# A change to a kernel

A Trainium2 kernel in raw Bass. Each change is traced through the code before it is run; then its result is given, and at the end why.

## The inputs

From the reference program:

~~~python
D_MODEL = 1024
BATCH = 1
SEQ = 512
DEPTH = 2
HEAD_DIM = 64
ATTN_Q_HEADS = D_MODEL // (2 * HEAD_DIM)
ATTN_KV_HEADS = max(1, ATTN_Q_HEADS // 4)
RET_HEADS = D_MODEL // (2 * HEAD_DIM)
ATTN_WIDTH = ATTN_Q_HEADS * HEAD_DIM
KV_WIDTH = ATTN_KV_HEADS * HEAD_DIM
RET_WIDTH = RET_HEADS * HEAD_DIM
MIX_WIDTH = ATTN_WIDTH + RET_WIDTH
IN_SPLITS = (ATTN_WIDTH,
             ATTN_WIDTH + KV_WIDTH,
             ATTN_WIDTH + 2 * KV_WIDTH,
             ATTN_WIDTH + 2 * KV_WIDTH + RET_WIDTH,
             ATTN_WIDTH + 2 * KV_WIDTH + 2 * RET_WIDTH,
             ATTN_WIDTH + 2 * KV_WIDTH + 3 * RET_WIDTH)
IN_WIDTH = ATTN_WIDTH + 2 * KV_WIDTH + 4 * RET_WIDTH
WINDOW = 128
ATTN_BLOCK = 128
RET_CHUNK = 128
ROPE_THETA = 10000.0
RET_THETA = 10000.0
D_FF = ((8 * D_MODEL // 3 + 127) // 128) * 128
LN_EPS = 1e-5
GN_EPS = 1e-6
DEEPNORM_ALPHA = (2 * DEPTH) ** 0.25
DEEPNORM_BETA = (8 * DEPTH) ** -0.25
DEPTH_2 = 1
N_META = 16
A_HEADS = 4
A_DK = 64
def setup_inputs(seed=0):
    out = dict(first_inputs(seed))
    for name, value in second_inputs(seed + 1).items():
        if name != "x":
            out[name + "_2"] = value
    return out
def setup_inputs(seed=0):
    import zlib
    import numpy as np
    out = dict(_drawn_inputs(seed))
    spreads = {}
    factors = {'attn_sinks': 8.0,
     'ffn1_norm_2': 4.47,
     'a_q_norm_2': 5.986,
     'a_k_norm_2': 6.563,
     'a_subln_2': 7.926,
     'b_kv_norm_2': 8.0,
     'b_q_norm_2': 8.0,
     'ffn2_norm_2': 8.0}
    for name, (base, spread) in spreads.items():
        noise = np.random.default_rng([zlib.crc32(name.encode()), seed]).standard_normal(out[name].shape)
        drawn = base * np.exp(spread * noise) if base else spread * noise
        out[name] = __import__('jax').numpy.asarray(drawn.astype(out[name].dtype))
    for name, factor in factors.items():
        out[name] = (out[name] * factor).astype(out[name].dtype)
    return out
~~~

## The kernel

This version passes the check below. Parts that the changes do not touch are left out, as marked.

~~~python
from contextlib import ExitStack
import numpy as np
import concourse.bass as bass
from concourse import mybir
F32 = mybir.dt.float32
F32R = mybir.dt.float32r
ALU = mybir.AluOpType
ACT = mybir.ActivationFunctionType
AX = mybir.AxisListType
P = 128
BIG = 1.0e30
SEQ = 512
META = 16
LEN = META + SEQ
TOK = slice(META, LEN)
MET = slice(0, META)
MID = META + SEQ // 2
HALF = LEN // 2
D = 1024
KT = D // P
DEPTH = 2
D_FF = 2816
FT = D_FF // P
# ... lines 24 to 41 left out
RAW_SLOTS = 4
SPLIT_SLOTS = 4
AHEAD = 3
GROUP = 3
WARM = 12
# ... lines 47 to 53 stand in the diff
TIMES_1 = {'turned': [0.38, 0, 0, 0.65, 0, 0.01, 0.1, 0, 0.07, 0.57, 0.17, 0.69, 0.17],
 'v_made': [2.53, 0.62, 0.26, 0.86, 1.58],
 'items': [6.34, 7.14, 8.68, 9.64, 12.97, 13.72, 16.16, 17.1],
# ... lines 57 to 103 left out
class Signal:
    def __init__(self, sem, base, keys, by):
        self.sem, self.by, self.keys, self.told = sem, by, list(keys), 0
        self.value = {k: base + by * (i + 1) for i, k in enumerate(self.keys)}
    def at(self, key):
        return self.sem, self.value[key]
    def inc(self, key):
        assert self.keys[self.told] == key, (self.keys[self.told], key)
        self.told += 1
        return self.sem, self.by
class Own:
    def __init__(self, sem):
        self.sem, self.count = sem, 0
    def inc(self):
        self.count += 1
        return self.sem, 1
    def done(self):
        return self.sem, self.count
class Queue:
    def __init__(self, eng):
        self.eng, self.seen = eng, {}
    def wait_ge(self, sem, value):
        if self.seen.get(id(sem), 0) < value:
            self.seen[id(sem)] = value
            self.eng.wait_ge(sem, value)
def pieces(matrix, col_tile, tiles, first=0):
# ... lines 130 to 134 left out
        at = min(range(count + 1 - n), key=lambda a: (max(age[a:a + n]), a))
# ... lines 136 to 140 left out
    plan, first = [], {}
    def ffn(name, gate, up, down):
        first[name] = len(plan)
# ... lines 144 to 149 left out
        first[name] = len(plan)
# ... lines 151 to 168 left out
def slot_plan(plan, first):
    own = {}
# ... lines 171 to 176 left out
    slot, before, roles = {}, {}, {}
# ... lines 178 to 181 left out
        elif u not in combined:
            slot[u], before[u] = ring.pop(0)
            ring.append((slot[u], u))
        elif combined[u] not in roles:
# ... lines 186 to 199 left out
def build(nc, t):
    ctx = ExitStack()
    with ctx:
        sb = lambda name, shape, dt=F32: ctx.enter_context(nc.sbuf_tensor(name, shape, dt))
        pe, act, dve = Queue(nc.tensor), Queue(nc.scalar), Queue(nc.vector)
        pool, sp = Queue(nc.gpsimd), Queue(nc.sync)
        sems = {}
        def signal(name, keys, by=1):
            keys = list(keys)
            if name not in sems:
                sems[name] = [ctx.enter_context(nc.semaphore(name)), 0]
            sem, base = sems[name]
            sems[name][1] += by * len(keys)
            return Signal(sem, base, keys, by)
# ... lines 214 to 217 left out
            x_turned = peek.enter_context(nc.sbuf_tensor("x_turned", [P, KT, LEN], F32R))
        x = sb("x", [P, KT, LEN])
        x_hi = sb("x_hi", [P, KT, LEN], F32R)
        x_lo = sb("x_lo", [P, KT, LEN], F32R)
# ... lines 222 to 224 left out
        hid = [sb(f"hid{i}", [P, LEN]) for i in range(2)]
        z_sum = sb("z_sum", [P, LEN])
        neg_mean = sb("neg_mean", [P, LEN])
# ... lines 228 to 232 left out
        half = sb("half", [P, P])
# ... lines 234 to 237 left out
        psum = ctx.enter_context(nc.psum_tensor("psum", [P, 8, 512], F32))
# ... lines 239 to 248 left out
        def gain(name, k=0, n=1):
            return gains[:, gain_at[name] + k:gain_at[name] + k + n]
# ... lines 251 to 272 left out
        w_used = signal("w_used", [u for u in everything if u not in out_first + out_second
                                   and u not in combined])
# ... lines 275 to 318 left out
        def sp_load(until):
            while turn["sp"] <= min(until, len(plan) - 1):
                u = turn["sp"]
                turn["sp"] += 1
                matrix, m, k0, n = plan[u]
                r = u % RAW_SLOTS
                if u >= RAW_SLOTS:
                    last = u - RAW_SLOTS
                    sp.wait_ge(*(raw_read[last] if last in combined else w_low(last)))
                nc.sync.dma_start(
                    w_raw[r][:, 0:n * P],
                    t[matrix][m, :, k0 * P:(k0 + n) * P]).then_inc(*loaded[r].inc(u))
# ... lines 331 to 333 left out
        def pe_piece(u, outs, operand, first, final, ks=None):
            n, s = plan[u][3], slot[u]
            ks = range(n) if ks is None else ks
            for i in ks:
                w_h, w_l = w_hi[s][:, i * P:(i + 1) * P], w_lo[s][:, i * P:(i + 1) * P]
                hi, lo, hi_made, lo_made = operand(plan[u][2] + i)
# ... lines 340 to 351 left out
        def pe_out(u, i, k0, out, c, operand):
            s = slot[u]
            for j in range(KT // 2):
                at = (i * KT // 2 + j) * P
                w_h, w_l = w_hi[s][:, at:at + P], w_lo[s][:, at:at + P]
                hi, lo, hi_made, lo_made = operand(k0 + j)
# ... lines 358 to 365 left out
        def outs_of(bank, wide, cut=None, part=None):
# ... lines 367 to 377 left out
        def pe_group(u0, wide, banks, entry, tiles=GROUP, held=None):
            entry.pe_begin()
            late = range(GROUP, tiles)
            order = [(0, range(min(tiles, GROUP))), (1, range(min(tiles, GROUP))), (0, late),
                     (1, late)] + [(k, range(tiles)) for k in range(2, KT)]
            def pe_high(part, k, members):
                hi, lo, hi_made, lo_made = x_operand(entry, part)(k)
# ... lines 385 to 399 left out
            for i in range(tiles):
                pe.wait_ge(*w_low(u0 + i))
                for k in range(KT):
                    w_l = w_lo[slot[u0 + i]][:, k * P:(k + 1) * P]
                    for out, c in outs_of(banks[i], wide):
                        done = nc.tensor.matmul(out, w_l, x_hi[:, k, c], start=False,
# ... lines 406 to 414 stand in the diff
                self.h_hi, self.h_lo = h_hi, h_lo
# ... lines 416 to 424 stand in the diff
                for f in range(first, FT + 1):
                    order += [("m5", f)] if f < FT else []
                    order += [("m7", f - 1)] if f > first else []
                    order += [("m1", f), ("m2", f)] if f < FT else []
# ... lines 429 to 451 left out
                self.second_half = signal("c_second", fs)
                turned = [(j, n) for j in range(2) for n in ("n1", "t3", "n2", "t4")]
# ... lines 454 to 478 stand in the diff
                    return self.joined.at(("gate_a", FT - 1))
                if b in self.r_banks:
# ... lines 481 to 524 stand in the diff
            def dve_turned_low(self, j):
                for n in ("n1", "t3", "n2", "t4"):
                    hi, lo = self.turned_pair(n, j)
                    dve.wait_ge(*self.t_high.at((j, n)))
                    nc.vector.tensor_tensor(lo, self.turned_raw(n), hi.bitcast(F32),
                                            ALU.subtract).then_inc(*self.t_low.inc((j, n)))
            def pe_product(self, name, f):
                role, at, block, b = {
# ... lines 533 to 541 left out
                for k in range(HALF_K):
                    c = (at * HALF_K + k) * P
                    w_h, w_l = w_hi[s][:, c:c + P], w_lo[s][:, c:c + P]
                    if name in ("m1", "m2", "m3"):
                        i = k if name == "m1" else HALF_K + k
                        cols = self.b if name == "m3" else self.a
                        hi, lo = x_hi[:, i, cols], x_lo[:, i, cols]
                    else:
# ... lines 550 to 555 stand in the diff
                    nc.tensor.matmul(self.out(b), w_l, hi, start=False, stop=False,
                                     skip_group_check=True)
                    done = nc.tensor.matmul(self.out(b), w_h, lo, start=False,
                                            stop=k == HALF_K - 1, skip_group_check=True)
                done.then_inc(*self.product_made.inc((name, f)))
            def pe(self, fill):
                first, last = self.f0, FT - 1
                pe.wait_ge(*self.t_high.at((1, "t4")))
                pe.wait_ge(*self.t_low.at((1, "t4")))
                for f in range(first, FT + 1):
                    if f <= last:
                        pe.wait_ge(*(self.joined.at(("gate_b", f - 2)) if f >= first + 2
                                     else self.direct_left(self.r_bank(f))))
                        self.pe_product("m5", f)
                    if f > first:
                        pe.wait_ge(*self.copied.at(("p2", f - 1)))
                        self.pe_product("m7", f - 1)
                    if f <= last:
# ... lines 574 to 576 left out
                        pe.wait_ge(*(self.joined.at(("gate_a", f - 1)) if f > first
# ... lines 578 to 581 left out
                    if f > first:
                        pe.wait_ge(*self.joined.at(("up_b", f - 1)))
                        self.pe_product("m4", f - 1)
                    if f <= last:
                        pe.wait_ge(*self.copied.at(("p1", f)))
# ... lines 587 to 589 left out
            def block(self, name, f):
# ... lines 591 to 593 left out
                first, second = slice(0, SEQ), slice(SEQ, 2 * SEQ)
# ... lines 595 to 597 left out
                raw, c = {"s1": (self.sums["s1"], first), "s3": (up[:, first], second),
# ... lines 599 to 601 left out
            def act_high(self, name, f):
# ... lines 603 to 605 left out
                raw, hi, _ = self.block(name, f)
# ... lines 607 to 611 left out
                else:
                    u += name == "up"
                    act.wait_ge(*loaded[u % RAW_SLOTS].at(u))
                if f > self.f0:
                    act.wait_ge(*self.product_made.at((used_by, f - 1)))
                else:
                    act.wait_ge(*used(self.roles[role][1]))
                nc.scalar.copy(hi, raw).then_inc(*self.high.inc((name, f)))
# ... lines 620 to 630 stand in the diff
                        act.wait_ge(*self.joined.at(("gate_b", f - 1)))
                    out, b, made = self.part["p2"], self.p_bank(f), "m6"
                act.wait_ge(*self.product_made.at((made, f)))
                nc.scalar.copy(out, self.out(b)).then_inc(*self.copied.inc((name, f)))
# ... lines 635 to 644 stand in the diff
                    if first <= f <= last:
                        self.act_high("later", f)
                    elif f > last:
# ... lines 648 to 654 stand in the diff
                        self.act_high("s3", f)
                        self.act_copy("p1", f)
                    if f < last:
# ... lines 658 to 669 left out
            def dve_low(self, name, f):
                raw, hi, lo = self.block(name, f)
                dve.wait_ge(*self.high.at((name, f)))
                nc.vector.tensor_tensor(lo, raw, hi.bitcast(F32), ALU.subtract).then_inc(
                    *self.low.inc((name, f)))
            def dve_sum(self, name, f):
                gate, up = (w_raw[(self.u0 + 2 * f + i) % RAW_SLOTS] for i in range(2))
                first, second = slice(0, SEQ), slice(SEQ, 2 * SEQ)
                u = self.u0 + 2 * f
                if name == "s1":
                    dve.wait_ge(*loaded[(u + 1) % RAW_SLOTS].at(u + 1))
# ... lines 681 to 684 left out
                elif name == "s2":
                    dve.wait_ge(*loaded[u % RAW_SLOTS].at(u))
# ... lines 687 to 693 left out
            def dve_join(self, name, f):
                h = self.h[f % 2]
                if name == "gate_a":
                    dve.wait_ge(*self.product_made.at(("m2", f)))
                    dve.wait_ge(*self.copied.at(("p1", f)))
                    if f >= 2:
                        dve.wait_ge(*(self.h_low_pool if f - 2 >= self.f0 else
                                      self.h_low).at(f - 2))
                    nc.vector.tensor_tensor(h[:, self.a], self.out(self.q_bank), self.part["p1"],
                                            ALU.add).then_inc(*self.joined.inc((name, f)))
                elif name == "gate_b":
                    dve.wait_ge(*self.product_made.at(("m3", f)))
                    dve.wait_ge(*self.copied.at(("p2", f)))
                    nc.vector.tensor_tensor(
                        h[:, self.b], self.out(self.r_bank(f)), self.part["p2"],
                        ALU.add).then_inc(*self.joined.inc((name, f)))
# ... lines 710 to 719 stand in the diff
                dve.wait_ge(*self.product_made.at(("m4", f)))
                dve.wait_ge(*self.silu.at(f))
                nc.vector.scalar_tensor_tensor(
                    h, self.out(self.p_bank(f)), -1.0, h, ALU.mult,
                    ALU.mult).then_inc(*self.first_half.inc(f))
            def dve(self, hidden, hidden_low, u_down, prepared):
                first, last = self.f0, FT - 1
                for f in range(first - 1, FT + 1):
# ... lines 728 to 736 left out
                    if first <= f <= last:
                        self.dve_low("s3", f)
                    if f < last:
# ... lines 740 to 775 stand in the diff
                    nc.gpsimd.tensor_tensor(
                        x[:, k, TOK], x_hi[:, k, TOK].bitcast(F32), x_lo[:, k, TOK].bitcast(F32),
                        ALU.add).then_inc(*self.rebuilt.inc(k))
        def ffn(tag, u0, wide, entry, leave, group=GROUP, prepare=None, six=range(6)):
            n_up, width = 2 * FT, 2 if wide else 1
            u_down = u0 + n_up
            f0 = COMBINED.get(tag, FT)
            n_direct = 2 * f0
            def bank(i):
                if wide:
                    return (i % 3) * 2
                return six[i % 6] if i < n_up else (i - n_up) % 4
            cols = slice(0, LEN) if wide else TOK
            own = ExitStack()
            h_cols = LEN if wide else SEQ
            h_first = 0 if wide else META
# ... lines 792 to 802 stand in the diff
            h_low = signal("h_low", range(f0))
            h_low_pool = signal("h_low_pool", range(f0, FT))
            last_bank = (bank(n_up + KT - 1), 1 if wide else 5)
            view = halves if wide else (lambda tile: tile)
            product = two_halves if wide else (lambda b: psum[:, b, :])
            def reader(i):
# ... lines 809 to 812 left out
                if i < n_up:
                    return gated.at(i // 2)
                return leave.z.at(i - n_up)
# ... lines 816 to 823 stand in the diff
            def hidden(k):
                return h_hi[:, k, :], h_lo[:, k, :], h_high.at(k), (
# ... lines 826 to 833 stand in the diff
                    if prepare and i in (3, 6):
                        prepare.pe((i - 3) // 3)
                    pe_wait_banks(held(i))
                    pe_piece(u0 + i, outs_of(bank(i), wide), x_operand(entry, None),
                             True, True).then_inc(*w_used.inc(u0 + i))
                def down_piece(m, p):
                    if p == 0:
                        pe_wait_banks(held(n_up + m))
                    u = u_down + 3 * m + p
                    pe_piece(u, down_outs(outs_of(bank(n_up + m), wide)), hidden, p == 0,
                             p == 2).then_inc(*w_used.inc(u))
# ... lines 845 to 855 left out
                pe_wait_banks(held(n_up + KT - 1))
# ... lines 857 to 861 left out
                pe_wait_banks([] if wide else left[last_bank[1]])
# ... lines 863 to 866 left out
                done.then_inc(*w_used.inc(u))
# ... lines 868 to 872 left out
            def ffn_act():
                act_split(u0 + group)
                for s in range(n_direct):
# ... lines 876 to 881 left out
                    elif s % 2:
# ... lines 883 to 885 left out
                        nc.scalar.activation(view(hid[f % 2][:, cols]), product(bank(2 * f)),
                                             ACT.Silu).then_inc(*silu.inc(f))
# ... lines 888 to 902 left out
            def dve_hidden(f):
                dve.wait_ge(*silu.at(f))
                dve.wait_ge(*w_used.at(u0 + 2 * f + 1))
# ... lines 906 to 912 left out
                made.then_inc(*gated.inc(f))
            def dve_hidden_low(f):
                dve.wait_ge(*h_high.at(f))
                nc.vector.tensor_tensor(
                    h_lo[:, f, h_at], hid[f % 2][:, cols], h_hi[:, f, h_at].bitcast(F32),
                    ALU.subtract).then_inc(*h_low.inc(f))
            def ffn_dve():
                dve_split(u0 + group)
# ... lines 921 to 926 stand in the diff
                        half.dve_turned_low(s // 4)
                    if prepare and s == 4:
                        prepare.dve(0)
# ... lines 930 to 935 left out
                    if entry.late and s % 2:
                        dve.wait_ge(*w_used.at(u0 + 2 * f))
                        dve.wait_ge(*entry.inverse.at(1))
                        if f >= 2:
                            dve.wait_ge(*h_low.at(f - 2))
                        nc.vector.tensor_tensor(
                            view(hid[f % 2][:, cols]), product(bank(2 * f)),
                            view(z_sum[:, cols]), ALU.mult).then_inc(*rooted.inc(f))
# ... lines 944 to 946 left out
                for s in range(n_up, n_up + 3 * KT - 2):
# ... lines 948 to 952 left out
                    if s == n_up + 1 and not half:
                        dve_hidden_low(FT - 1)
# ... lines 955 to 961 stand in the diff
            leave.n_up, leave.bank = n_up, bank
            ffn_pe()
            ffn_act()
            ffn_dve()
            if prepare:
                prepare.pool()
# ... lines 968 to 973 stand in the diff
                    left[bank(n_up + m) + b] = [leave.z.at(m)]
            for part in (0, 1):
                left[last_bank[part]] = [leave.z.at((KT - 1, part))]
            own.close()
            leave.finish()
        class Norm:
            def __init__(self, tag, wide, u_next, ends=True, splits=True, in_parts=False):
                self.tag, self.wide, self.u_next = tag, wide, u_next
                self.cut = HALF if wide else MID
                self.parts = (0, 1)
                begin = 0 if wide else META
                self.cols = (slice(begin, self.cut), slice(self.cut, LEN))
                self.all = slice(begin, LEN)
                both = [(k, p) for p in (0, 1) for k in range(KT)]
                if in_parts:
                    self.z = signal("z", both)
                    self.sq = signal("sq", both)
                    self.sq_total = signal("sq_total", [key for key in both if 0 < key[0] < KT - 1])
                elif ends:
                    last = [(KT - 1, 0), (KT - 1, 1)]
                    self.half_down = signal("half_down", [0])
                    self.z = signal("z", [*range(KT - 1), *last])
                    self.sq = signal("sq", [*range(KT - 1), *last])
                    self.sq_total = signal("sq_total", range(1, KT - 1))
                self.summed = signal("summed", (0, 1))
                self.root = signal("root", (0, 1))
                self.inverse = signal("inverse", (0, 1))
                if not self.late:
                    self.scaled = signal("scaled", both)
                if splits:
                    self.high = signal("x_high", both)
                    self.low = signal("x_low", both)
            def n(self, part):
                return self.cols[part].stop - self.cols[part].start
            late = False
# ... lines 1009 to 1013 left out
            def hi(self, k, part):
                return self.high.at((k, part))
            def lo(self, k, part):
# ... lines 1017 to 1080 left out
        class LayerNorm(Norm):
            def __init__(self, tag, scale, g, b, eps_col, u_next, splits=True, in_parts=False):
                Norm.__init__(self, tag, False, u_next, True, splits, in_parts)
                self.scale, self.g, self.b, self.eps_col = scale, g, b, eps_col
                both = [(k, p) for p in (0, 1) for k in range(KT)]
                self.mean_summed = signal("mean_summed", [0])
                self.negated = signal("neg_mean", [0])
                self.mean2 = signal("mean2", (0, 1))
                self.variance = signal("variance", (0, 1))
                self.centred = signal("centred", both)
                self.moved = signal("x_moved", self.moved_keys())
            def moved_keys(self):
                return range(KT)
            def x_done(self, m):
                return self.moved.at(m)
# ... lines 1096 to 1233 left out
            def __init__(self, tag, g, b, u_next, x_done, splits=True):
                LayerNorm.__init__(self, tag, 2.0 * ALPHA, g, b, 2, u_next, splits)
                self.x_before = x_done
                self.total = signal("z_total", range(1, EARLY))
                self.shifted = signal("shifted", [*range(EARLY, KT), *range(EARLY)])
# ... lines 1239 to 1302 left out
            def __init__(self, tag, wide, g, u_next, x_done=None, scale=1.0, ends=True,
                         in_parts=False):
                Norm.__init__(self, tag, wide, u_next, ends, True, in_parts)
                self.g, self.x_before, self.scale = g, x_done, scale
                self.y = [hid[0], hid[1], neg_mean, square[0]]
            def x_done(self, m):
                return self.z.at(m) if m < KT - 1 else self.z.at((m, 1))
# ... lines 1310 to 1450 left out
            def __init__(self, tag, g, b, g2, u_next, x_done):
                FfnNorm.__init__(self, tag, g, b, u_next, x_done, False)
                both = [(k, p) for p in (0, 1) for k in range(KT)]
                self.second = SecondNorm(tag + "_rms", True, g2, u_next, ends=False)
                self.second.first = self
                self.sq2 = signal("sq2", both)
                self.total2 = signal("total2", [key for key in both if key[0]])
            def moved_keys(self):
                return [(k, p) for p in (0, 1) for k in range(KT)]
            def x_done(self, m):
                return self.moved.at((m, 1))
# ... lines 1462 to 1492 left out
                def out(*at):
                    for i in at:
                        self.act_out(*order[i])
# ... lines 1496 to 1615 left out
            def __init__(self, x_done):
                RmsNorm.__init__(self, "out", False, None, None, x_done, 0.5)
                self.stored = signal("stored", range(KT + 1), by=16)
# ... lines 1619 to 1636 left out
            def __init__(self, tag, g, b, u_next, u_out, x_done):
                LayerNorm.__init__(self, tag, ALPHA, g, b, 0, u_next, True, True)
                self.x_before, self.u_out, self.u_second = x_done, u_out, u_out + OUT_PAIRS
                both = [(k, p) for p in (0, 1) for k in range(KT)]
                self.z_first = signal("z_first", range(KT))
                self.total = signal("z_total", range(1, EARLY))
                self.shifted = signal("shifted", range(KT))
                self.left_sum = signal("left_sum", [key for key in both if 0 < key[0] < KT - 1])
# ... lines 1645 to 2453 left out
        class Mix2Norm(LateRoot):
            def __init__(self, tag, g, u_next, u_out, x_done):
                RmsNorm.__init__(self, tag, False, g, u_next, in_parts=True)
                self.u_out, self.u_second, self.first_before = u_out, u_out + OUT_PAIRS, x_done
                self.z_first = signal("z_first", range(KT))
            def x_done(self, m):
                return self.z.at((m, 1))
# ... lines 2461 to 2524 left out
                    self.pool_squares_part(part)
            def finish(self):
# ... lines 2527 to 2532 stand in the diff
            u_out = u0 + IN_TILES_2
            own = ExitStack()
            tensor = lambda name, shape, dt=F32: own.enter_context(
                nc.sbuf_tensor("b2_" + name, shape, dt))
# ... lines 2537 to 2583 left out
            kind = {**{j: ("q_i", j) for j in range(4)}, 4: ("k_i", 0), 5: ("w_i", 0),
# ... lines 2585 to 2589 left out
            wide = lambda tile: tile in kind and kind[tile][0] in wide_kinds
# ... lines 2591 to 2647 left out
            tile_bank, _ = bank_plan(tile_uses, 0, 4)
# ... lines 2649 to 3338 left out
            second = IN_TILES_2 + KT
# ... lines 3340 to 3357 left out
        x_loaded = [signal(f"x_loaded{k}", [k], by=16) for k in range(KT)]
# ... lines 3359 to 3366 left out
        class Start:
            parts, cut, late = (0,), None, False
# ... lines 3369 to 3372 left out
            def x_done(self, m):
                return start_low.at(m)
            def hi(self, k, part):
                return start_high.at(k)
            def lo(self, k, part):
# ... lines 3378 to 3429 left out
        entry = Start()
        for layer in range(DEPTH):
# ... lines 3432 to 3447 left out
            else:
                norm = BlockNorm(f"ln3_{layer}", f"ln3_g{layer}", f"ln3_b{layer}", "ffn1_norm",
                                 stage_first["b2_ffn1"], entry.x_done)
            ffn(f"ffn2_{layer}", stage_first[f"ffn2_{layer}"], False, entry, norm, WIDE_GROUP,
# ... lines 3452 to 3457 stand in the diff
        norm = Mix2Norm("ffn2_norm", "ffn2_norm", stage_first["b2_ffn2"],
                        stage_first["b2_mix"] + IN_TILES_2, entry.x_done)
# ... lines 3460 to 3467 left out
def half_features(tiles, order):
    n, _, k = tiles.shape
# ... lines 3470 to 3511 left out
    at, cols, n = {}, [], 0
    for name, v in parts.items():
        at[name] = (n, n + v.shape[1])
# ... lines 3515 to 3529 left out
def kernel(**inputs):
# ... lines 3531 to 3572 left out
    gain_at, cols = {}, []
# ... lines 3574 to 3593 left out
    arrays["flip"] = np.eye(P, dtype=np.float32)[::-1].copy()
    arrays["half"] = np.kron(np.eye(2, dtype=np.float32), np.ones((HD, HD), np.float32))
    arrays["rope"] = rotary_tables()
# ... lines 3597 to 3609 stand in the diff
    return np.ascontiguousarray(np.asarray(result).T)[None]
~~~

## The check

Each version is built for the chip and then run in the instruction-level simulator with its race detector on. The run must end, and the outputs must be finite and agree with the reference within bounds. A version can fail by a data race, a semaphore race, a deadlock, NaN or inf, wrong values, a read of memory that it has not written, or a refusal by the build. The simulator fills memory that was never written with NaN and refuses most reads of bytes that still belong to an earlier tile.

## Change 1, to the kernel above

~~~diff
--- before.py
+++ after.py
@@ -47,7 +47,7 @@
 WIDE_GROUP = 5
 PIECE = 8
 EARLY = 6
-COMBINED = {"ffn1_0": 4, "ffn2_0": 4, "ffn1_1": 4, "ffn2_1": 4}
+COMBINED = {"ffn1_0": 4, "ffn2_0": 4, "ffn1_1": 4, "ffn2_1": 4, "b2_ffn1": 4, "b2_ffn2": 4}
 HALF_K = KT // 2
 WIDTH = SEQ // 2
 OUT_PAIRS = KT // 2
@@ -406,9 +406,22 @@
                                                 stop=k == KT - 1, skip_group_check=True)
                 done.then_inc(*w_used.inc(u0 + i))
                 entry.pe_within(2, i)
+        def sp_store_x(u_next, done, cols):
+            sp_load(u_next + RAW_SLOTS - 1)
+            told = signal("x_stored", range(KT), by=16)
+            for k in range(KT):
+                sp.wait_ge(*done(k))
+                nc.sync.dma_start(t["x_kept"][k, :, cols], x[:, k, cols]).then_inc(*told.inc(k))
+            return told
         class Combined:
-            def __init__(self, tag, u0, f0, own, freed, bank, entry, h, silu, h_high, h_low,
-                         h_low_pool, h_hi, h_lo):
+            def __init__(self, tag, u0, f0, own, wide, freed, bank, entry, h, silu, h_high, h_low,
+                         h_low_pool, h_hi, h_lo, normed):
+                self.wide, self.normed = wide, normed
+                self.u_direct = u0 + 2 * f0 - 1
+                self.width = w = HALF if wide else WIDTH
+                self.a = slice(0, HALF) if wide else slice(META, MID)
+                self.b = slice(HALF, LEN) if wide else slice(MID, LEN)
+                self.cols = slice(self.a.start, LEN)
                 self.u0, self.f0, self.entry, self.h = u0, f0, entry, h
                 self.direct_free, self.direct_bank = freed, bank
                 self.silu, self.h_high, self.h_low, self.h_low_pool = silu, h_high, h_low, h_low_pool
@@ -416,9 +429,8 @@
                 self.roles = roles[tag]
                 tensor = lambda name, shape, dt: own.enter_context(
                     nc.sbuf_tensor(f"{name}_{tag}", shape, dt))
-                self.t_hi = tensor("t_hi", [P, 2, HALF_K, WIDTH], F32R)
-                self.t_lo = tensor("t_lo", [P, 2, HALF_K, WIDTH], F32R)
-                self.up_b = tensor("up_b", [P, WIDTH], F32)
+                self.t_hi = tensor("t_hi", [P, 2, HALF_K, w], F32R)
+                self.t_lo = tensor("t_lo", [P, 2, HALF_K, w], F32R)
                 fs = range(f0, FT)
                 first, last = f0, FT - 1
                 order = []
@@ -454,25 +466,35 @@
                 self.t_raw = signal("t_raw", turned)
                 self.t_high = signal("t_high", turned)
                 self.t_low = signal("t_low", turned)
-                self.rebuilt = signal("x_rebuilt", range(KT))
+                if entry.late:
+                    self.back = [signal(f"x_loaded{k}", [k], by=16) for k in range(KT)]
+                    self.x_before = lambda k: self.back[k].at(k)
+                    self.made = signal("x_normed", (0, 1, 4, 5, 2, 3, 6, 7))
+                    self.new_high = signal("x_new_high", ("a1", "a2", "b2"))
+                    self.new_low = signal("x_new_low", ("a1", "a2", "b2"))
+                else:
+                    self.rebuilt = signal("x_rebuilt", range(KT))
+                    self.x_before = self.rebuilt.at
                 for f in fs:
                     raw_read[u0 + 2 * f] = self.summed.at(("s3", f))
                     raw_read[u0 + 2 * f + 1] = self.low.at(("up", f))
                 for n in ("m2", "m3", "m7", "m4"):
                     half_used[tag, n, last] = self.product_made.at((n, last))
-                self.p_banks = [bank(i) for i in (2, 0, 1)]
-                self.q_bank, *self.r_banks = sorted(bank(i) for i in (3, 4, 5))
-                self.a, self.b = slice(META, MID), slice(MID, LEN)
+                if wide:
+                    self.p_banks, self.q_bank, self.r_banks = [0, 2, 3], 5, [4, 1]
+                else:
+                    self.p_banks = [bank(i) for i in (2, 0, 1)]
+                    self.q_bank, *self.r_banks = sorted(bank(i) for i in (3, 4, 5))
                 self.sums = {"s1": sq_sum[:, 0:SEQ], "s2": square[0][:, 0:SEQ],
                              "s4": square[1][:, 0:SEQ]}
-                self.part = {"r": (neg_mean[:, 0:WIDTH], neg_mean[:, HALF:HALF + WIDTH]),
-                             "p1": z_sum[:, 0:WIDTH], "p2": z_sum[:, HALF:HALF + WIDTH]}
+                self.part = {"r": (neg_mean[:, 0:w], neg_mean[:, HALF:HALF + w]),
+                             "p1": z_sum[:, 0:w], "p2": z_sum[:, HALF:HALF + w]}
             def p_bank(self, f):
                 return self.p_banks[(f - self.f0) % 3]
             def r_bank(self, f):
                 return self.r_banks[(f - self.f0) % 2]
             def out(self, b):
-                return psum[:, b, 0:WIDTH]
+                return psum[:, b, 0:self.width]
             def bank_left(self, b):
                 fs = range(self.f0, FT)
                 if b == self.q_bank:
@@ -481,44 +503,80 @@
                     return self.joined.at(("gate_b", [f for f in fs if self.r_bank(f) == b][-1]))
                 return self.first_half.at([f for f in fs if self.p_bank(f) == b][-1])
             def direct_left(self, b):
-                tile = [i for i in range(2 * self.f0) if self.direct_bank(i) == b][-1]
-                return self.direct_free(tile)
+                banks = lambda i: range(self.direct_bank(i),
+                                        self.direct_bank(i) + (2 if self.wide else 1))
+                return self.direct_free([i for i in range(2 * self.f0) if b in banks(i)][-1])
             def turned(self, name, k):
                 if name in ("n1", "n2"):
                     i = ("n1", "n2").index(name)
                     return self.t_hi[:, i, k, :], self.t_lo[:, i, k, :]
-                at, c = (0 if name == "t3" else HALF_K) + k // 2 * 2, META + k % 2 * WIDTH
-                return (x_turned[:, at, c:c + WIDTH], x_turned[:, at + 1, c:c + WIDTH])
+                at = (0 if name == "t3" else HALF_K) + k // 2 * 2
+                c = (self.a, self.b)[k % 2]
+                return x_turned[:, at, c], x_turned[:, at + 1, c]
             def turned_pair(self, name, j):
                 if name in ("n1", "n2"):
                     i = ("n1", "n2").index(name)
                     return (self.t_hi[:, i, 2 * j:2 * j + 2, :],
                             self.t_lo[:, i, 2 * j:2 * j + 2, :])
                 at = (0 if name == "t3" else HALF_K) + 2 * j
-                return tuple(x_turned[:, at + i, TOK].rearrange("p (k c) -> p k c", k=2)
+                return tuple(x_turned[:, at + i, self.cols].rearrange("p (k c) -> p k c", k=2)
                              for i in range(2))
             def turned_raw(self, name):
                 buf = {"n1": square[0], "n2": square[1], "t3": sq_sum, "t4": neg_mean}[name]
-                return buf[:, 0:SEQ].rearrange("p (k c) -> p k c", k=2)
+                return buf[:, 0:2 * self.width].rearrange("p (k c) -> p k c", k=2)
+            def source(self):
+                return self.normed if self.entry.late else x
+            def source_columns(self, c):
+                first = self.cols.start if self.entry.late else 0
+                return slice(c.start - first, c.stop - first)
+            def source_made(self, k):
+                return self.made.at(k) if self.entry.late else self.entry.x_done(k)
+            def dve_normed(self, *ks):
+                for k in ks:
+                    dve.wait_ge(*self.entry.inverse.at(1))
+                    dve.wait_ge(*self.entry.x_done(k))
+                    nc.vector.scalar_tensor_tensor(
+                        self.normed[:, k, :], x[:, k, self.cols], gain(self.entry.g, k),
+                        z_sum[:, self.cols], ALU.mult, ALU.mult).then_inc(*self.made.inc(k))
+            def renewed(self, name):
+                ks = slice(0, HALF_K) if name == "a1" else slice(HALF_K, KT)
+                c = self.b if name == "b2" else self.a
+                return (self.normed[:, ks, self.source_columns(c)], x_hi[:, ks, c],
+                        x_lo[:, ks, c])
+            def act_renew(self):
+                act.wait_ge(*w_used.at(self.u_direct))
+                act.wait_ge(*self.made.at(KT - 1))
+                for name in ("a1", "a2", "b2"):
+                    raw, hi, _ = self.renewed(name)
+                    nc.scalar.copy(hi, raw).then_inc(*self.new_high.inc(name))
+            def dve_renew(self, *names):
+                for name in names:
+                    raw, hi, lo = self.renewed(name)
+                    dve.wait_ge(*self.new_high.at(name))
+                    nc.vector.tensor_tensor(lo, raw, hi.bitcast(F32),
+                                            ALU.subtract).then_inc(*self.new_low.inc(name))
             def dve_turned(self, j):
+                x, a, b = self.source(), self.source_columns(self.a), self.source_columns(self.b)
                 k1, k2 = slice(2 * j, 2 * j + 2), slice(HALF_K + 2 * j, HALF_K + 2 * j + 2)
                 for k in (*range(2 * j, 2 * j + 2), *range(HALF_K + 2 * j, HALF_K + 2 * j + 2)):
-                    dve.wait_ge(*self.entry.x_done(k))
+                    dve.wait_ge(*self.source_made(k))
                 n1, n2, t3, t4 = (self.turned_raw(n) for n in ("n1", "n2", "t3", "t4"))
-                nc.vector.tensor_tensor(n1, x[:, k1, self.a], x[:, k1, self.b],
+                nc.vector.tensor_tensor(n1, x[:, k1, a], x[:, k1, b],
                                         ALU.subtract).then_inc(*self.t_raw.inc((j, "n1")))
-                nc.vector.tensor_tensor(t3, x[:, k2, self.b], x[:, k1, self.b],
+                nc.vector.tensor_tensor(t3, x[:, k2, b], x[:, k1, b],
                                         ALU.subtract).then_inc(*self.t_raw.inc((j, "t3")))
                 dve.wait_ge(*self.t_raw.at((j, "n1")))
                 nc.vector.scalar_tensor_tensor(
-                    n2, n1, -1.0, x[:, k2, self.b], ALU.mult,
+                    n2, n1, -1.0, x[:, k2, b], ALU.mult,
                     ALU.subtract).then_inc(*self.t_raw.inc((j, "n2")))
                 dve.wait_ge(*self.t_raw.at((j, "n2")))
                 nc.vector.scalar_tensor_tensor(
-                    t4, n2, -1.0, x[:, k2, self.a], ALU.mult,
+                    t4, n2, -1.0, x[:, k2, a], ALU.mult,
                     ALU.subtract).then_inc(*self.t_raw.inc((j, "t4")))
             def act_turned(self, j):
                 act.wait_ge(*self.t_raw.at((j, "t4")))
+                if self.entry.late:
+                    act.wait_ge(*self.entry.x_stored.at(KT - 1))
                 for n in ("n1", "t3", "n2", "t4"):
                     nc.scalar.copy(self.turned_pair(n, j)[0], self.turned_raw(n)).then_inc(
                         *self.t_high.inc((j, n)))
@@ -550,6 +608,10 @@
                         hi, lo = self.turned(
                             {"m4": "t4", "m5": "n1", "m6": "n2", "m7": "t3"}[name], k)
                     pe.wait_ge(*self.high.at((block, f)))
+                    if self.entry.late and name in ("m1", "m2", "m3"):
+                        new = {"m1": "a1", "m2": "a2", "m3": "b2"}[name]
+                        pe.wait_ge(*self.new_high.at(new))
+                        pe.wait_ge(*self.new_low.at(new))
                     nc.tensor.matmul(self.out(b), w_h, hi, start=opens and k == 0, stop=False,
                                      skip_group_check=True)
                     pe.wait_ge(*self.low.at((block, f)))
@@ -620,11 +682,13 @@
             def act_copy(self, name, f):
                 if name == "r":
                     if f >= self.f0 + 2:
-                        act.wait_ge(*self.joined.at(("up_b", f - 2)))
+                        act.wait_ge(*self.second_half.at(f - 2))
                     out, b, made = self.part["r"][f % 2], self.r_bank(f), "m5"
                 elif name == "p1":
                     if f > self.f0:
                         act.wait_ge(*self.joined.at(("gate_a", f - 1)))
+                    elif self.entry.late:
+                        act.wait_ge(*self.gated.at(self.f0 - 1))
                     out, b, made = self.part["p1"], self.p_bank(f), "m1"
                 else:
                     if f > self.f0:
@@ -635,10 +699,12 @@
             def act_hidden(self, f):
                 act.wait_ge(*self.first_half.at(f))
                 act.wait_ge(*self.second_half.at(f))
-                nc.scalar.copy(self.h_hi[:, f, :], self.h[f % 2][:, TOK]).then_inc(
+                nc.scalar.copy(self.h_hi[:, f, :], self.h[f % 2][:, self.cols]).then_inc(
                     *self.h_high.inc(f))
             def act(self, hidden, u_down, stored):
                 first, last = self.f0, FT - 1
+                if self.entry.late:
+                    self.act_renew()
                 for f in range(first - 1, FT + 1):
                     if stored and f == first + 3:
                         stored()
@@ -648,7 +714,7 @@
                         act_split(u_down + 1)
                     if f > first:
                         act.wait_ge(*self.joined.at(("gate_b", f - 1)))
-                        h = self.h[(f - 1) % 2][:, TOK]
+                        h = self.h[(f - 1) % 2][:, self.cols]
                         nc.scalar.activation(h, h, ACT.Silu).then_inc(*self.silu.inc(f - 1))
                     if first <= f <= last:
                         self.act_copy("r", f)
@@ -710,10 +776,9 @@
                 else:
                     dve.wait_ge(*self.product_made.at(("m7", f)))
                     dve.wait_ge(*self.copied.at(("r", f)))
-                    if f > self.f0:
-                        dve.wait_ge(*self.second_half.at(f - 1))
                     nc.vector.scalar_tensor_tensor(
-                        self.up_b[:], self.out(self.p_bank(f)), -1.0, self.part["r"][f % 2],
+                        self.part["r"][f % 2], self.out(self.p_bank(f)), -1.0,
+                        self.part["r"][f % 2],
                         ALU.mult, ALU.subtract).then_inc(*self.joined.inc((name, f)))
             def dve_first_half(self, f):
                 h = self.h[f % 2][:, self.a]
@@ -740,36 +805,49 @@
                         self.dve_sum("s1", f + 1)
                         self.dve_sum("s2", f + 1)
                         self.dve_sum("s4", f + 1)
+                    if f == first and self.entry.late:
+                        hidden()
                     if first <= f <= last:
                         self.dve_join("gate_a", f)
                     if f < last:
                         self.dve_low("s1", f + 1)
+                        if f < first and self.entry.late:
+                            self.dve_renew("a1")
                         self.dve_low("gate", f + 1)
+                        if f < first and self.entry.late:
+                            self.dve_renew("a2")
                     elif f == last:
                         dve_split(u_down)
-                    if f == first:
+                    if f == first and not self.entry.late:
                         hidden()
                     elif f > first:
                         self.dve_first_half(f - 1)
                     if first <= f <= last:
                         self.dve_low("up", f)
+                    if f == first and self.entry.late:
+                        self.dve_renew("b2")
                     if f == first:
                         hidden_low()
                     if prepared and f == first + 1:
                         prepared()
+            def sp_back(self):
+                sp.wait_ge(*self.product_made.at(("m4", FT - 1)))
+                for k in range(KT):
+                    nc.sync.dma_start(x[:, k, self.cols],
+                                      t["x_kept"][k, :, self.cols]).then_inc(*self.back[k].inc(k))
             def pool(self):
                 for f in range(self.f0, FT):
                     h = self.h[f % 2]
                     pool.wait_ge(*self.joined.at(("up_b", f)))
                     pool.wait_ge(*self.silu.at(f))
-                    nc.gpsimd.tensor_tensor(h[:, self.b], self.up_b[:], h[:, self.b],
+                    nc.gpsimd.tensor_tensor(h[:, self.b], self.part["r"][f % 2], h[:, self.b],
                                             ALU.mult).then_inc(*self.second_half.inc(f))
                     pool.wait_ge(*self.h_high.at(f))
                     nc.gpsimd.tensor_tensor(
-                        self.h_lo[:, f, :], h[:, TOK], self.h_hi[:, f, :].bitcast(F32),
+                        self.h_lo[:, f, :], h[:, self.cols], self.h_hi[:, f, :].bitcast(F32),
                         ALU.subtract).then_inc(*self.h_low_pool.inc(f))
                 pool.wait_ge(*self.product_made.at(("m4", FT - 1)))
-                for k in range(KT):
+                for k in () if self.entry.late else range(KT):
                     for part in self.entry.parts:
                         pool.wait_ge(*self.entry.hi(k, part))
                         pool.wait_ge(*self.entry.lo(k, part))
@@ -792,11 +870,18 @@
             with ExitStack() as peek:
                 if prepare:
                     prepare.allot(peek, 2 * FT * h_cols)
+            normed = None
+            if entry.late:
+                with ExitStack() as peek:
+                    peek.enter_context(nc.sbuf_tensor(
+                        "before_normed_" + tag, [P, (2 * FT - KT) * h_cols], F32))
+                    normed = peek.enter_context(
+                        nc.sbuf_tensor("normed_" + tag, [P, KT, h_cols], F32))
             h_hi = own.enter_context(nc.sbuf_tensor("h_hi_" + tag, [P, FT, h_cols], F32R))
             h_lo = own.enter_context(nc.sbuf_tensor("h_lo_" + tag, [P, FT, h_cols], F32R))
             h_at = slice(0, h_cols)
             if entry.late:
-                rooted = signal("ffn_rooted", range(FT))
+                rooted = signal("ffn_rooted", range(f0))
             silu = signal("ffn_silu", range(FT))
             gated = signal("ffn_gated", range(f0))
             h_high = signal("h_high", range(FT))
@@ -816,8 +901,8 @@
             def held(i):
                 before = [j for j in range(i) if bank(j) == bank(i)
                           and not n_direct <= j < n_up]
-                if i >= n_up and f0 < FT and (i - n_up) < 4:
-                    return [half.bank_left(bank(i))]
+                if i >= n_up and f0 < FT and (i - n_up) < (3 if wide else 4):
+                    return [half.bank_left(bank(i) + b) for b in range(width)]
                 if before:
                     return [reader(before[-1])]
                 return [w for b in range(width) for w in left[bank(i) + b]]
@@ -826,8 +911,9 @@
                     h_low if k < f0 else h_low_pool).at(k)
             def down_outs(outs):
                 return [(out, slice(c.start - h_first, c.stop - h_first)) for out, c in outs]
-            half = Combined(tag, u0, f0, own, reader, bank, entry, hid, silu, h_high, h_low,
-                            h_low_pool, h_hi, h_lo) if f0 < FT else None
+            half = Combined(tag, u0, f0, own, wide, reader, bank, entry, hid, silu, h_high, h_low,
+                            h_low_pool, h_hi, h_lo, normed)
+            half.gated = gated
             def ffn_pe():
                 pe_group(u0, wide, [bank(i) for i in range(group)], entry, group, held)
                 for i in range(group, n_direct):
@@ -921,6 +1007,8 @@
                 for s in range(n_direct):
                     f = s // 2
                     dve_split(u0 + s + AHEAD)
+                    if entry.late and s in (0, 1, 2):
+                        half.dve_normed(*((0, 1, 4), (5, 2), (3, 6, 7))[s])
                     if half and s == 1:
                         half.dve_turned(0)
                     if half and s in (2, 5):
@@ -955,7 +1043,7 @@
                     if s > n_up:
                         leave.dve_after(*divmod(s - n_up, 3))
             if half:
-                leave.x_before = half.rebuilt.at
+                leave.x_before = half.x_before
             leave.u_last = u_down + 3 * KT - 1
             leave.last_bank = last_bank
             leave.u_down = u_down
@@ -968,6 +1056,9 @@
             if half:
                 half.pool()
             pool_split(u0 + n_up + 3 * KT - 1)
+            if entry.late:
+                sp_load(u_down + RAW_SLOTS - 1)
+                half.sp_back()
             sp_load(u0 + n_up + 3 * KT - 1)
             for m in range(KT - (3 if wide else 4), KT - 1):
                 for b in range(width):
@@ -2527,6 +2618,7 @@
                 self.end_act()
                 self.end_dve()
                 self.end_pool()
+                self.x_stored = sp_store_x(self.u_next, self.x_done, TOK)
                 self.leave_banks()
         def mixer_2(entry, leave):
             u0 = stage_first["b2_mix"]
@@ -3452,6 +3544,8 @@
                 six=(3, 4, 5, *(entry.bank(q) for q in (13, 14, 15))))
             entry = norm
         block = norm
+        block.second.x_done = block.x_done
+        block.second.x_stored = sp_store_x(block.u_next, block.x_done, slice(0, LEN))
         norm = RmsNorm("mix_norm", True, "mix_norm", stage_first["b2_mix"], block.x_done, 0.5)
         ffn("b2_ffn1", stage_first["b2_ffn1"], True, block.second, norm)
         entry = norm
@@ -3597,13 +3691,14 @@
     arrays["tables"], table_at = shape_tables()
     arrays["distance_hot"], arrays["distance_mask"] = distance_buckets()
     nc = bacc.Bacc("TRN2", target_bir_lowering=False, num_devices=1,
-                   dynamic_dma_scratch_size=4096)
+                   dynamic_dma_scratch_size=2048)
     t = {"gain_at": gain_at, "table_at": table_at}
     feed = {}
     for name, a in arrays.items():
         feed["in_" + name] = a
         t[name] = nc.dram_tensor("in_" + name, a.shape, F32, kind="ExternalInput").ap()
     t["out"] = nc.dram_tensor("out", (D, SEQ), F32, kind="ExternalOutput").ap()
+    t["x_kept"] = nc.dram_tensor("x_kept", (KT, P, LEN), F32, kind="Internal").ap()
     t["bias_rows"] = nc.dram_tensor("bias_rows", (8, REL_N), F32, kind="Internal").ap()
     build(nc, t)
     result = run_bass_kernel_spmd(nc, [feed], core_ids=[0]).results[0]["out"]
~~~

### Trace

1. Hunks in order.
- `COMBINED` gains `b2_ffn1` and `b2_ffn2` (f0 = 4).
- `sp_store_x` DMAs x to DRAM `x_kept` on semaphore `x_stored`.
- `Combined` takes `wide` and `normed`, widens t_hi/t_lo to `w`, drops `up_b`, adds `x_normed`, `x_new_high`, `x_new_low` and further `x_loaded{k}` values, and fixes wide PSUM banks.
- `direct_left` covers two banks per tile; `turned*` use a/b/cols.
- `dve_normed`, `act_renew` and `dve_renew` are new; `act_turned` waits for `x_stored`.
- `pe_product` waits for the new pair; `act_copy` r and p1 get other waits.
- `up_b` is joined in place in `part["r"]`; `hidden()` moves earlier when late; `sp_back` reloads x.
- `ffn` places `normed` over later h_lo bytes, shortens `rooted`, changes `held`.
- The late entries get `x_stored`; DMA scratch is halved; `x_kept` is declared.

2. Where does `normed` lie? `before_normed` has (2·22−8) = 36 tiles of h_cols, then 8 tiles. h_hi takes tiles 0..21 and h_lo 22..43, so `normed` is h_lo tiles 14..21. These belong to f = 14..21, written by the pool at `self.h_lo[:, f, :]` after `h_high.at(f)`. The readers of `normed` are `dve_turned`, `act_renew` and `dve_renew`, the last being `dve_renew("b2")` at f = 4. h_high(14) follows first_half(14), which DVE issues long after, and PE's m3(4) has waited for `new_low` b2. Direct h_lo writes touch only tiles 0..3. Ordered. Wide bytes: 36·528·4 = 76032, a multiple of 32, so no padding shifts it.

3. Is x destroyed before it is saved? `x_turned` shares x's bytes, by its reads and the peek allocation. For j = 0, t3 uses tiles 0,1 and t4 tiles 4,5. `dve_normed` runs (0,1,4) at s=0 and (5,2) at s=1, just before `dve_turned(0)`, which waits `made` for 0,1,4,5. `made` is keyed (0,1,4,5,2,3,6,7), matching the calls including (3,6,7) at s=2. ACT writes after `t_raw.at((j, "t4"))` and `x_stored.at(KT - 1)`. The stores and normed reads are therefore complete. Whether the entry norm's own readers of x include a pool instruction still open then lies in left-out lines.

4. Does the `x_stored` count hold? Eight DMAs add 16 each: 128 for the first entry, 256 for the second by `signal`'s base. The Trainium skill's DMA page warns that in-flight DMAs sharing a semaphore make intermediate waits unsound; here the only wait is on the full total, so nothing else can meet it. The reloads use one semaphore per k, with a later value each time.

5. Is the DRAM read after the write ordered? `sp_back` waits `product_made.at(("m4", FT - 1))`. PE began its half after t_high(1,t4), ACT after `x_stored` 128. The DMA page says only a completion semaphore orders dependent DMAs, and this chain supplies it. PE runs m7(21), then m4(21), so x_turned's last reader has finished before x is reloaded. The second store of `x_kept` waits for z values, which rest on x_before = `back[k]`, so it follows the earlier reloads. Columns agree: 0..528 for b2_ffn1, TOK for b2_ffn2.

6. Can SP block itself? `sp_store_x` first loads through u_next+3. DVE's first split asks u0+0+3 = that piece. u0+4 comes behind the stores, which need only the entry's x; `act_turned` needs the stores. In `ffn`, loads run through u_down+3, then `sp_back` waits m4(21). u_down+3 needs the raw slot of u_down−1, released by `low` of up(21). m4(21) uses no down piece beyond that. No cycle.

7. `act_renew` overwrites x_hi, which direct pieces read. It waits `w_used.at(u0 + 7)`, PE's last direct piece, and made(7), the last key. x_lo is written only after `new_high`. m1 reads k 0..3 in a, m2 k 4..7 in a, m3 k 4..7 in b; these equal a1, a2, b2 exactly, and PE waits for both semaphores. Non-wide `source_columns` subtracts META=16, giving 0..256 and 256..512 of 512.

8. Does the new order on DVE and ACT close a loop? ACT runs `act_renew` before its highs. DVE at f=3 does low s1, renew a1, low gate, renew a2; each waits on earlier ACT work. At f=4 `hidden()` comes before gate_a. ACT's p1(4) waits gated(3), made in `hidden()`, and gate_a(4) waits p1(4). With the old position that would cycle; the moved call removes it. What precedes `hidden()` on DVE includes low s3(4), whose ACT high is issued before p1. Renew b2 comes after gate_a, but m3 is likely issued after m1 and m2; where `pe` issues it is left out.

9. z_sum holds the inverse root and becomes p1/p2. DVE's last use is the direct hidden tiles; gated(3) gates p1, and p2 follows on ACT. Is `part["r"]` safe as both input and output? up_b(f) writes r[f%2] in place elementwise, after copied r. The pool reads it for second_half(f); ACT's next copy, r(f+2), now waits `second_half.at(f - 2)` in its own numbering. For r(6): second_half(4) needs silu(4), issued at ACT trip 5, and no earlier pool work. For r(21): second_half(19) needs pool's h_low(18), hence h_high(18). The exact trip of `act_hidden` is left out, but two trips remain between. The pool touches only SBUF.

10. neg_mean also holds raw t4. Its reader `dve_turned_low(1)` finishes before PE starts (`t_low.at((1, "t4"))`), and r(4) waits m5(4). Closed.

11. PSUM, wide: p 0,2,3, q 5, r 4,1. Direct tiles 0..7 use pairs 0/1, 2/3, 4/5; last users are 6, 7, 5. `direct_left` gives tile 5 for banks 4 and 5, 6 for 0 and 1, 7 for 2 and 3. 264 floats fit a bank. Down tiles 44,45,46 start on 4,0,2 and wait for `bank_left` on both banks; tile 47 has bank 4 and waits leave.z of tile 44, the last earlier tile on that bank. `(3 if wide else 4)` matches. The matmul bits are restarted by `opens and k == 0`, as before; those lines' roles are partly left out.

12. Space: the wide ffn takes 92928 + 16896 = 109824 bytes, the old narrow combined one 90112 + 17408 = 107520. Growth of that peak is 2304, against a scratch cut of 2048. The full total cannot be formed. Whether any Pool DMA needs more scratch is not printed either.

13. `half` is now never None for the six tags, so `half.gated` is safe. `block.second.x_done` is given from the first norm, and `leave.x_before` uses `back`. `rooted` has f0 keys, as needed by s < 8.

14. No fault closes. Riskiest access: ACT writing x_turned over x, closed by the `x_stored` wait together with `made`. Remaining doubt is in space and unseen entry-norm readers. Forecast: it should pass.

Verdict before the run: it passes the check (chance of passing: 70 in 100).

### Result

The version passed the check. It also gave the right result on a Trainium2 chip.

## Why change 1 passed

A near version deadlocked:

~~~text
DeadlockException: Deadlock detected!
simulate(): machine quiescent with 49 timeline(s) still parked — deadlock:
  core 0 I-32384: parked on SemWait { wait: SyncWait { sync_type: semaphore, id: 107, ant_name: Some("w_high"), wait_mode: sem_ge_imm, wait_value: Some(258), wait_reg: None }, receive_overhead_ns: 29 }
  core 0 I-32402
~~~

From that version to this one:

~~~diff
--- before.py
+++ after.py
@@ -882,5 +882,5 @@
             h_at = slice(0, h_cols)
             if entry.late:
-                rooted = signal("ffn_rooted", range(FT))
+                rooted = signal("ffn_rooted", range(f0))
             silu = signal("ffn_silu", range(FT))
             gated = signal("ffn_gated", range(f0))
~~~

The easy place to break is the size of `ffn_rooted`. `signal` keeps one semaphore per name and advances the next base with `sems[name][1] += by * len(keys)`, whether or not every key is told. The rule comes from the code: a name used again needs, in every use before the last, exactly as many increments as declared keys.

With `b2_ffn1` and `b2_ffn2` in `COMBINED`, f0 is 4. The multiply with `.then_inc(*rooted.inc(f))` runs under `for s in range(n_direct)`, n_direct = 8, only for odd s: four increments. `range(f0)` declares four, so the second late ffn waits for 5 to 8 and gets them.

The near version has `range(FT)`: 22 keys, 4 increments. The first late ffn works at 1 to 4. The second starts at base 22, so its first key is 23, while its first increment brings the semaphore to 5 and all four only to 8. Its consumer can never proceed. The part of the message printed names only a wait on `w_high` for 258, not one on `ffn_rooted`, so it shows the stall downstream; the consumer of `rooted` is in lines left out, and that ACT stops there and withholds later weight splits is likely. The one differing line is the tie.

Before the change `COMBINED.get(tag, FT)` gave f0 = FT for both tags, so 22 keys met 22 increments.

The trace in hindsight. Step 13 settled the deciding point, with "`rooted` has f0 keys, as needed by s < 8": odd s below 8 gives four increments, against four keys. It did not spell out that surplus keys would shift the next base.

Steps 3, 8, 9 and 11 leaned on left-out lines: the entry norm's readers of x, where m3 is issued in `pe`, the trip of `act_hidden`, and the roles opening the accumulations. In step 9, "two trips remain between" is a guess.

The pass settles that the build found space after the scratch cut, the doubt in step 12, and that no race or deadlock showed in the run. The separate chip run gave the right result.

To carry over. When a change shortens the loop that increments a reused named semaphore, recount the declared keys against the increments for each use, since surplus keys move the base of the next use beyond reach.
